# A change to a kernel

A Trainium2 kernel in raw Bass. Each change is traced through the code before it is run; then its result is given, and at the end why.

## The inputs

From the reference program:

~~~python
D_MODEL = 1024
BATCH = 1
SEQ = 512
DEPTH = 2
CHUNK = 64
LEFT_CHUNKS = 8
BAND_CHUNKS = LEFT_CHUNKS + 1
BAND_LEN = BAND_CHUNKS * CHUNK
HEAD_DIM = 64
MIX_A_WIDTH = D_MODEL // 2
MIX_B_WIDTH = D_MODEL - MIX_A_WIDTH
A_HEADS = MIX_A_WIDTH // HEAD_DIM
MAX_REL = 2 * CHUNK
SSM_GROUP = 16
SSM_GROUPS = MIX_B_WIDTH // SSM_GROUP
SSM_STATE = 64
DT_MIN = 1e-3
DT_MAX = 1e-1
C_WIDTH = D_MODEL
C_HEADS = C_WIDTH // HEAD_DIM
SB_BLOCK = 128
D_FF = -(-8 * D_MODEL // (3 * 256)) * 256
DEEPNORM_ALPHA = (2 * DEPTH) ** 0.25
DEEPNORM_BETA = (8 * DEPTH) ** -0.25
LN_EPS = 1e-5
N_EVEN = (DEPTH + 1) // 2
N_ODD = DEPTH // 2
EVEN_IN = 3 * MIX_A_WIDTH + MIX_B_WIDTH
ODD_IN = 3 * C_WIDTH
kernel_name = "hybrid_chunkattn_s5_stickbreak_deepnorm"
~~~

The reference program's inputs, by name, type and shape:

~~~text
x: float32 [1, 512, 1024]
even_w_in: float32 [1, 1024, 2048]
even_rel_bias: float32 [1, 8, 257]
ssm_lambda_re: float32 [1, 32, 64]
ssm_lambda_im: float32 [1, 32, 64]
ssm_b_re: float32 [1, 32, 64, 16]
ssm_b_im: float32 [1, 32, 64, 16]
ssm_c_re: float32 [1, 32, 16, 64]
ssm_c_im: float32 [1, 32, 16, 64]
ssm_d: float32 [1, 32, 16]
ssm_log_dt: float32 [1, 32]
ssm_glu_w: float32 [1, 512, 512]
ssm_glu_b: float32 [1, 512]
even_w_out: float32 [1, 1024, 1024]
odd_w_in: float32 [1, 1024, 3072]
odd_w_out: float32 [1, 1024, 1024]
ffn_w1: float32 [2, 1024, 2816]
ffn_w3: float32 [2, 1024, 2816]
ffn_w2: float32 [2, 2816, 1024]
ln_mix_g: float32 [2, 1024]
ln_mix_b: float32 [2, 1024]
ln_ffn_g: float32 [2, 1024]
ln_ffn_b: float32 [2, 1024]
~~~

## The kernel

This version passes the check below. Parts that the changes do not touch are left out, as marked.

~~~python
import math
from contextlib import ExitStack
import numpy as np
import concourse.bass as bass
from concourse import mybir
P = 128
D = 1024
S = 512
KT = D // P
NT = S // P
DFF = 2816
FT = DFF // P
WA = 512
AT = WA // P
HD = 64
A_HEADS = WA // HD
C_HEADS = D // HD
CHUNK = 64
MAX_REL = 2 * CHUNK
NREL = 2 * MAX_REL + 1
G, GI, PS = 32, 16, 64
PAIRS = G // 2
GQ = G // AT
PQ = PAIRS // AT
L = P // GI
NC = S // L
ALPHA = 4.0 ** 0.25
EPS = 1e-5
QSCALE = HD ** -0.5
MASKED = -1e30
WB = 1024
RAW = 3
WS = 5
TAIL = 4
ALU = mybir.AluOpType
ACT = mybir.ActivationFunctionType
F32 = mybir.dt.float32
F32R = mybir.dt.float32r
AX = mybir.AxisListType
# ... lines 40 to 42 left out
ROUNDER = 1.5 * 2.0 ** 23
PI_BELOW = 3.1415925
HEAD_PAIRS = C_HEADS // 2
PIECE = (((3, 0),), ((2, 0), (0, 384)), ((1, 0),))
PIECE_W = (512, 512, 256)
PIECES = 3 * HEAD_PAIRS
def build(nc, x, even_w_in, rel, lam_re, lam_im, b_re, b_im, c_re, c_im, d_skip, log_dt, glu_w, glu_b,
          even_w_out, odd_w_in, odd_w_out, w1, w3, w2, ln_mix_g, ln_mix_b, ln_ffn_g, ln_ffn_b, out):
    blocks = []
    def feature_tile(w, c0):
        blocks.append(w[:, c0:c0 + P].rearrange("(k p) n -> p k n", p=P))
    def row_tiles(w, r0, c0, cols):
        n = WB // cols
        blocks.append(w[r0:r0 + n * P, c0:c0 + cols].rearrange("(k p) n -> p k n", p=P))
# ... lines 57 to 65 left out
    GLU = len(blocks)
    for b in range(2):
        blocks.append(glu_w[0][:, b * 256:(b + 1) * 256].rearrange("(k p) n -> p k n", p=P))
    EOUT = len(blocks)
    for k in range(KT):
        row_tiles(ewo, k * P, 0, D)
    FFN = [len(blocks), 0]
    def ffn_blocks(layer):
        FFN[layer] = len(blocks)
        for m in range(FT):
            feature_tile(w1[layer], m * P)
            feature_tile(w3[layer], m * P)
        for k in range(FT):
            row_tiles(w2[layer], k * P, 0, D)
    ffn_blocks(0)
    OV = len(blocks)
    for k in range(KT):
        row_tiles(owi, k * P, 2 * D, D)
    OQK = len(blocks)
# ... lines 85 to 87 left out
    OOUT = len(blocks)
# ... lines 89 to 91 left out
    NBLK = len(blocks)
    ctx = ExitStack()
    with ctx:
        base = 16512
        fence = ctx.enter_context(nc.sbuf_tensor("fence", [P, (229344 - base) // 4], F32))
        at = [base]
        def put(name, shape, dt=F32, off=None):
            o = at[0] if off is None else off
            t = nc.alloc_sbuf_tensor_at(name, shape, dt, offset=o)
            size = (4 * int(np.prod(shape[1:])) + 31) // 32 * 32
            if off is None:
                at[0] += size
            return t, o + size
        def fixed(name, shape, dt=F32):
            return put(name, shape, dt)[0]
        raw = fixed("raw", [P, RAW, WB])
        whi = fixed("whi", [P, WS, WB], F32R)
# ... lines 109 to 129 left out
        def even(name, shape, dt=F32):
            t, e[0] = put(name, shape, dt, e[0])
            assert e[0] <= arena_end, (name, e[0] - arena_end)
            return t
        pt = even("pt", [P, NT, S])
        bias = even("bias", [P, 2, S])
# ... lines 136 to 194 left out
        ps = ctx.enter_context(nc.psum_tensor("ps", [P, 8, S], F32))
        psf = ps[:].rearrange("p b n -> p (b n)")
        u_dram = nc.dram_tensor("u_scratch", (AT, P, S), F32, kind="Internal").ap()
        y_dram = nc.dram_tensor("y_scratch", (AT, P, S), F32, kind="Internal").ap()
        rel_dram = nc.dram_tensor("rel_scratch", (A_HEADS, 5 * P), F32, kind="Internal").ap()
        def sem(name):
            return ctx.enter_context(nc.semaphore(name))
# ... lines 202 to 230 left out
            sem(n) for n in ("y_gelu", "y_hi", "y_ready", "glu_done", "glu_sig", "ob_ready", "ob_hi", "mix_b"))
        acc_done, var_ready, std_ready, rstd_ready, scaled, h_ready, h_last, lnp_landed, h_landed = (
            sem(n) for n in ("acc_done", "var_ready", "std_ready", "rstd_ready", "scaled", "h_ready", "h_last",
                             "lnp_landed", "h_landed"))
        silu_ready, g_ready, g_hi, g_lo = (sem(n) for n in ("silu_ready", "g_ready", "g_hi", "g_lo"))
        ov_out, qk_hi, qk_out = sem("ov_out"), sem("qk_hi"), sem("qk_out")
        z_done, beta_ready, keep_ready, k_ready, w_ready, wt_done, wt_act, wt_dve, opv_done, o_out, newest_ready = (
            sem(n) for n in ("z_done", "beta_ready", "keep_ready", "k_ready", "w_ready", "wt_done", "wt_act",
                             "wt_dve", "opv_done", "o_out", "newest_ready"))
        omix_hi, omix = sem("omix_hi"), sem("omix")
        early_done, early_added = sem("early_done"), sem("early_added")
        dve_self, act_self = sem("dve_self"), sem("act_self")
        out_stored = sem("out_stored")
        ITEMS = [(hd, i) for hd in range(A_HEADS) for i in range(NT)]
        TICKS = len(ITEMS) + NT - 1
        STEPS = 5
        TOEP = 16 * L * 2
        PERIOD = 7
        SSM_BANK = (7, 5)
        def ssm_steps(n):
            after = [(n // PERIOD - 1, 4)] if n % PERIOD == 0 else []
            now = [(n // PERIOD, n % PERIOD)] if n % PERIOD < 4 else []
            return [(q, st) for q, st in after + now if 0 <= q < AT]
        def ssm_read(q, st):
            k = STEPS * q + st
            return ssm_out[k % 2], k // 2 + 1
        X_USED = 24
        def qk_of(n):
            return n // 4 + 2 if n % 4 == 3 and n // 4 + 2 < 2 * AT else None
        EARLY_K = KT // 2
        MIX_AT = {20: range(EARLY_K), 22: (4, 5), 23: (6,)}
        EARLY_AT = {n: (2 * (n - 21), 2 * (n - 21) + 1) for n in range(21, 25)}
        EARLY = [(t, half) for t in range(NT) for half in range(2)]
        LEAD = 2
        def oqk_runs(n):
            p, r = divmod(n + 1, 3)
            runs = (((2 * p + 2, 0, 5),), ((2 * p + 2, 5, 8), (2 * p + 3, 0, 3)), ((2 * p + 3, 3, 8),))[r]
            return [run for run in runs if run[0] < 2 * KT]
        def oqk_ends(n):
            return [m for m, _, end in oqk_runs(n) if end == KT]
        def piece_cols(t, w):
            return t[:, 0:2 * w].rearrange("p (h x) -> p h x", h=2)
        def z_of(n):
            return ps[:, 2 * (n % 2):2 * (n % 2) + 2, 0:PIECE_W[n % 3]]
        def segments_upto(n):
            return sum(2 * len(PIECE[i % 3]) for i in range(n))
        def turned_out_by(n):
            return (wt_act, n // 3 + 1) if n % 3 == 1 else (wt_dve, n // 3 * 2 + (1 if n % 3 == 0 else 2))
        def qk_bank(n):
            return 7 if n == 1 else 6
        block = ctx.enter_context(nc.Block())
        @block.sync
        def _(sp_):
            eng = nc.sync
            issued = [0]
            def weights_upto(n):
                while issued[0] < min(n, NBLK):
                    b = issued[0]
                    if b >= RAW:
                        sp_.wait_ge(w_lo, b - RAW + 1)
                    src = blocks[b]
                    dst = raw[:, b % RAW, :].rearrange("p (k n) -> p k n", k=src.shape[1])
                    eng.dma_start(dst, src).then_inc(w_landed[b % RAW], 16)
                    issued[0] += 1
            xt = x[0].rearrange("(t p) d -> t p d", p=P)
            eng.dma_start(pl[:, 7, :], lam_re[0].rearrange("(a b) p -> a (b p)", b=2)).then_inc(lam_landed, 16)
            eng.dma_start(pl[:, 8, :], lam_im[0].rearrange("(a b) p -> a (b p)", b=2)).then_inc(lam_landed, 16)
            eng.dma_start(dt2[:], log_dt[0].rearrange("(a b) -> a b", b=2)).then_inc(lam_landed, 16)
            eng.dma_start(h[:, 0, :], xt[0]).then_inc(x_landed[0], 16)
            weights_upto(1)
            for t in range(1, NT):
                eng.dma_start(h[:, t, :], xt[t]).then_inc(x_landed[t], 16)
            weights_upto(2)
            eng.dma_start(bnr[:], b_re[0].rearrange("(a b) p i -> (b p) a i", b=2)).then_inc(b_landed, 16)
            eng.dma_start(bni[:], b_im[0].rearrange("(a b) p i -> (b p) a i", b=2)).then_inc(b_landed, 16)
            for dst, src in ((cdr, c_re), (cdi, c_im)):
                for dup in range(2):
                    eng.dma_start(dst[:, :, dup, :], src[0].rearrange("(t g) j p -> (g j) t p", g=GQ)).then_inc(
                        c_landed, 16)
            eng.dma_start(reltab[:], rel[0]).then_inc(rel_landed, 16)
            for b in range(2):
                eng.dma_start(dd[b * GI:(b + 1) * GI], d_skip[0].rearrange("(a b) j -> b a j", b=2)[b]
                              .partition_broadcast(GI)).then_inc(d_landed, 16)
            eng.dma_start(glub[:], glu_b[0].rearrange("(t p) -> p t", p=P), allow_slow_non_contiguous=True).then_inc(glub_landed, 16)
            weights_upto(5)
            for q in range(AT):
                weights_upto(q + 7)
                sp_.wait_ge(proj_out, q + 1)
                eng.dma_start(u_dram[q], uP[:].rearrange("p s c -> p (s c)")).then_inc(u_stored, 16)
                sp_.wait_ge(u_stored, 16 * (q + 1))
                src = u_dram[q].rearrange("(g i) (s c) -> s i g c", g=GQ, s=L)
                for s in range(L):
                    r = L - 1 - s
                    eng.dma_start(u8[GI * r:GI * (r + 1), q], src[s]).then_inc(u_landed[q], 16)
            def load_bias(hd):
                if hd >= 2:
                    sp_.wait_ge(s_biased, NT * (hd - 1))
                src = bass.AP(rel_dram.tensor, hd * 5 * P, [[1, P], [1, S]])
                eng.dma_start(bias[:, hd % 2, :], src).then_inc(bias_landed[hd % 2], 16)
# ... lines 330 to 357 left out
            for n in range(TICKS):
                if qk_of(n) is not None:
                    weights_upto(2 * AT + qk_of(n) + 7)
                if n % NT == 1 and 0 < n // NT < A_HEADS - 1:
                    load_bias(n // NT + 1)
                ssm_moves(ssm_steps(n))
            def load_norm(n):
                for i, p in enumerate([(ln_mix_g, ln_mix_b), (ln_ffn_g, ln_ffn_b)][n % 2]):
                    eng.dma_start(lnp[:, i, :], p[n // 2].partition_broadcast(P)).then_inc(lnp_landed, 16)
# ... lines 367 to 390 left out
        def _(pool):
# ... lines 392 to 406 left out
            def lower_upto(n):
                while split[0] < min(n, NBLK):
                    b = split[0]
                    pool.wait_ge(w_hi, b + 1)
                    eng.tensor_tensor(wlo[:, b % WS, :], raw[:, b % RAW, :], whi[:, b % WS, :].bitcast(F32),
                                      ALU.subtract).then_inc(w_lo, 1)
                    split[0] += 1
            own = [0]
            def link(ins):
                own[0] += 1
                ins.then_inc(pool_self, 1)
                pool.wait_ge(pool_self, own[0])
            def sum_of_products(o_, a, b, c, d, op, signal, value):
                n = int(np.prod(o_.shape[1:]))
                t0, t1 = (gt[:, k, 0:n].rearrange("p (a b c) -> p a b c", b=o_.shape[2], c=GI) for k in range(2))
                eng.tensor_tensor(t0, a, b, ALU.mult).then_inc(pool_self, 1)
                own[0] += 1
                link(eng.tensor_tensor(t1, c, d, ALU.mult))
                eng.tensor_tensor(o_, t0, t1, op).then_inc(signal, 1)
                pool.wait_ge(signal, value)
            def build_in(q):
                if q:
                    pool.wait_ge(ssm_done, STEPS * (q - 1) + 2)
                pq = slice(q * PQ, (q + 1) * PQ)
                sh = (P, PQ, L, GI)
                b_r = bbr[:, pq].unsqueeze(2).broadcast_to(sh)
                b_i = bbi[:, pq].unsqueeze(2).broadcast_to(sh)
                a_r, a_i = (pw[:, k, pq, 0:L].unsqueeze(3).broadcast_to(sh) for k in range(2))
                sum_of_products(wnr[:], b_r, a_r, b_i, a_i, ALU.subtract, wn_ready, 2 * q + 1)
                sum_of_products(wni[:], b_r, a_i, b_i, a_r, ALU.add, wn_ready, 2 * q + 2)
# ... lines 437 to 457 left out
            for n in range(TICKS):
                if n % PERIOD == 2 and n // PERIOD + 1 < AT:
                    build_in(n // PERIOD + 1)
                if n and n % PERIOD == 0 and n // PERIOD < AT:
                    build_out(n // PERIOD)
                if qk_of(n) is not None:
                    lower_upto(2 * AT + qk_of(n) + 5)
            def norm(n, f):
                lower_upto(f + 1)
                for t in range(NT - 1):
                    if t == NT - 2:
                        lower_upto(f + 2)
                    pool.wait_ge(scaled, (NT - 1) * n + t + 1)
                    if t == 0:
                        pool.wait_ge(lnp_landed, 32 * (n + 1))
                    eng.tensor_tensor(h[:, t, :], h[:, t, :], lnp[:, 1, :], ALU.add).then_inc(h_ready, 1)
# ... lines 474 to 476 left out
            for n in range(PIECES):
                for m in oqk_ends(n):
                    lower_upto(min(OQK + m + WS + 1, OOUT + WS))
            lower_upto(OOUT + WS)
            norm(2, FFN[1])
            norm(3, NBLK)
        @block.scalar
        def _(act):
# ... lines 485 to 487 left out
            def upper_upto(n):
                while rounded[0] <= min(n, NBLK - 1):
                    b = rounded[0]
                    act.wait_ge(w_landed[b % RAW], 16 * (b // RAW + 1))
                    if b >= WS:
                        act.wait_ge(w_used, b - WS + 1)
                    eng.copy(whi[:, b % WS, :], raw[:, b % RAW, :]).then_inc(w_hi, 1)
                    rounded[0] += 1
            def link(ins):
                own[0] += 1
                ins.then_inc(act_self, 1)
                act.wait_ge(act_self, own[0])
            def upper_x(n, t):
                act.wait_ge(turned, NT * n + t + 1)
                eng.copy(xhi[:, :, t * P:(t + 1) * P],
                         psf[:, 2 * t * S:2 * (t + 1) * S].rearrange("p (k n) -> p k n", k=KT)).then_inc(x_hi, 1)
# ... lines 504 to 537 left out
            def ssm_outs(steps):
                for q, s in steps:
                    k = STEPS * q + s
                    bank = ps[:, SSM_BANK[k % 2], :]
                    if s in (0, 1):
                        act.wait_ge(ssm_done, k + 1)
                        eng.copy((winr, wini)[s][:].rearrange("p a n -> p (a n)"), bank).then_inc(ssm_out[k % 2], 1)
                    if s == 4:
                        act.wait_ge(ssm_done, k + 1)
                        if q:
                            act.wait_ge(y_stored, 16 * q)
                        eng.copy(y8[:].rearrange("p g c -> p (g c)"), bank).then_inc(ssm_out[k % 2], 1)
            def qk_out(n):
                if n % 2 == 0:
                    project_out(AT + n, qT[:, n // 2, :].rearrange("p (t n) -> p t n", n=P)[:, :, ::-1], QSCALE)
                else:
                    project_out(AT + n, kT[:, n // 2, :])
# ... lines 555 to 557 left out
            for n in range(2):
                upper_upto(2 * AT + n + 4)
                qk_out(n)
            def softmax_exp(n):
                w = (ITEMS[n][1] + 1) * P
                act.wait_ge(s_negmax, n + 1)
                eng.activation(sc[:, n % 3, 0:w], sc[:, n % 3, 0:w], ACT.Exp, bias=sm[:, n % 3, 1:2],
                               accum_out=sm[:, n % 3, 2:3]).then_inc(s_exp, 1)
            def turned_out(n):
                hd, i = ITEMS[n]
                act.wait_ge(pt_done, n + 1)
                if hd and i == 0:
                    act.wait_ge(pv_done, hd)
                eng.copy(pt[:, 0:i + 1, i * P:(i + 1) * P],
                         ps[:, 2 + n % 2, 0:(i + 1) * P].rearrange("p (j n) -> p j n", n=P)[:, :, ::-1]).then_inc(
                             pt_out, 1)
            def pair_keep(j):
                act.wait_ge(pv_done, 2 * j + 2)
                if j == 0:
                    act.wait_ge(u_stored, 16 * AT)
                    act.wait_ge(bd_ready, 4)
                eng.copy(kept[:, j, :], ps[:, 6, :]).then_inc(ao_kept, 1)
            def pair_upper(j):
                if j < 2:
                    act.wait_ge(ao_kept, j + 1)
                else:
                    act.wait_ge(pv_done, 2 * j + 2)
                act.wait_ge(w_used, GLU)
                eng.copy(xhi[:, j, :], kept[:, j, :] if j < 2 else ps[:, 6, :]).then_inc(ao_hi, 1)
# ... lines 587 to 593 left out
            for n in range(TICKS):
# ... lines 595 to 599 left out
                if qk_of(n) is not None:
                    qk_out(qk_of(n))
                    upper_upto(2 * AT + qk_of(n) + 5)
                if n in (10, 18):
# ... lines 604 to 630 left out
            def norm(n, f):
                def std(t):
                    act.wait_ge(var_ready, NT * n + t + 1)
                    eng.activation(lns[:, t, 1:2], lns[:, t, 0:1], ACT.Sqrt).then_inc(std_ready, 1)
                for t in range(NT - 1):
                    if n < 3 and t == 2:
                        upper_x(n + 1, 0)
                        upper_x(n + 1, 1)
# ... lines 639 to 647 left out
            def product(first, nk):
                for k in range(nk):
                    upper_upto(first + k)
# ... lines 651 to 661 left out
                    eng.copy(ghi[:, m, :], gt[:, m % 2, :]).then_inc(g_hi, 1)
                product(f + 2 * FT, FT)
            product(EOUT, KT)
            upper_upto(FFN[0])
            norm(0, FFN[0])
            ffn(0)
            upper_upto(OV)
            norm(1, OV)
            product(OV, KT)
            upper_upto(OQK + 3)
            act.wait_ge(w_used, OV + KT)
            for t in (3, 0, 1, 2):
                eng.copy(ov[:, t, :], psf[:, 2 * t * S:2 * (t + 1) * S]).then_inc(ov_out, 1)
            def stick_gates(n):
                w = PIECE_W[n % 3]
                act.wait_ge(z_done, n + 1)
                if n >= 2:
                    act.wait_ge(k_ready, segments_upto(n - 1))
                eng.activation(piece_cols(keep[:, n % 2], w), z_of(n), ACT.Sigmoid, scale=-1.0).then_inc(keep_ready, 1)
                if n >= 2:
                    act.wait_ge(w_ready, n - 1)
                eng.activation(piece_cols(beta[:, n % 2], w), z_of(n), ACT.Sigmoid).then_inc(beta_ready, 1)
            def weights_out(n):
                act.wait_ge(wt_done, n + 1)
                act.wait_ge(opv_done, n // 3)
                for i, x0 in PIECE[n % 3]:
                    ins = eng.copy(wT[:, :, 0:i + 1, i * P:(i + 1) * P],
                                   ps[:, 4:6, x0:x0 + (i + 1) * P].rearrange("p h (j x) -> p h j x", x=P))
                ins.then_inc(wt_act, 1)
            def oqk_outs(n):
                act.wait_ge(w_used, OQK + n + 1)
                if n >= 4 and n % 2 == 0:
                    act.wait_ge(z_done, 3 * (n // 2 - 1))
                hi = oqk_hi[:, n // 2 % 2, n % 2, :]
                if n % 2 == 0:
                    eng.mul(hi, ps[:, qk_bank(n), :], QSCALE).then_inc(qk_hi, 1)
                else:
                    eng.copy(hi, ps[:, qk_bank(n), :]).then_inc(qk_hi, 1)
            def pair_out(j):
                act.wait_ge(opv_done, j + 1)
                eng.copy(oatt[:, j, :], ps[:, 7, :]).then_inc(o_out, 1)
            def mix_upper(j):
                act.wait_ge(o_out, j + 1)
                act.wait_ge(w_used, OOUT)
                eng.copy(xhi[:, j, :], oatt[:, j, :]).then_inc(omix_hi, 1)
            for n in range(LEAD):
                upper_upto(OQK + n + 4)
                oqk_outs(n)
            for n in range(-1, PIECES + 1):
                if n + 1 < PIECES:
                    stick_gates(n + 1)
                if n >= 5 and n % 3 == 2:
                    pair_out((n - 5) // 3)
                for m in oqk_ends(n):
                    oqk_outs(m)
                    upper_upto(min(OQK + m + WS, OOUT + WS - 1))
                for j in MIX_AT.get(n, ()):
                    mix_upper(j)
                if n > 0 and (n - 1) % 3 == 1:
                    weights_out(n - 1)
            upper_upto(OOUT + 6)
            pair_out(KT - 1)
            mix_upper(KT - 1)
            upper_upto(OOUT + 7)
            upper_upto(FFN[1])
            norm(2, FFN[1])
            ffn(1)
            norm(3, NBLK)
        @block.vector
        def _(dve):
            eng = nc.vector
            own = [0]
            def count(ins):
                own[0] += 1
                ins.then_inc(dve_self, 1)
            def settle():
                dve.wait_ge(dve_self, own[0])
            def link(ins):
                count(ins)
                settle()
            def tt(o_, a, b, op):
                return eng.tensor_tensor(o_, a, b, op)
            def lower_x(n, t):
                dve.wait_ge(x_hi, NT * n + t + 1)
                cols = slice(t * P, (t + 1) * P)
                tt(xlo[:, :, cols], psf[:, 2 * t * S:2 * (t + 1) * S].rearrange("p (k n) -> p k n", k=KT),
                   xhi[:, :, cols].bitcast(F32), ALU.subtract).then_inc(x_ready, 1)
            def products4(a_r, a_i, b_r, b_i, n, shape):
                v4 = [t[:, 0:n] if len(shape) == 1 else
                      t[:, 0:n].rearrange("p (a b) -> p a b", b=shape[-1]) if len(shape) == 2 else
                      t[:, 0:n].rearrange("p (a b c) -> p a b c", b=shape[-2], c=shape[-1]) for t in t4]
                for o_, (a, b) in zip(v4, ((a_r, b_r), (a_i, b_i), (a_r, b_i), (a_i, b_r))):
                    count(tt(o_, a, b, ALU.mult))
                settle()
                return v4
            def cmul(o_r, o_i, a_r, a_i, b_r, b_i, n, shape):
                v4 = products4(a_r, a_i, b_r, b_i, n, shape)
                count(tt(o_r, v4[0], v4[1], ALU.subtract))
                count(tt(o_i, v4[2], v4[3], ALU.add))
                settle()
            AR, AI, FR, FI, M8, CS, SN, LR, LI, M, MAG, TH, RS, RC, A, B, C_, D_ = range(18)
            dve.wait_ge(lam_landed, 48)
            dve.wait_ge(dt_ready, 1)
            dtb = dt2[:].unsqueeze(2).broadcast_to((PAIRS, 2, PS))
            def q_(i):
                return pl[:, i, :]
            def q2(i):
                return pl[:, i, :].rearrange("a (b p) -> a b p", b=2)
            tt(q2(M), q2(LR), dtb, ALU.mult).then_inc(m_ready, 1)
            link(tt(q2(TH), q2(LI), dtb, ALU.mult))
            link(eng.tensor_scalar(q_(A), q_(TH), 1 / (2 * math.pi), ROUNDER, ALU.mult, ALU.add))
            link(eng.tensor_scalar(q_(A), q_(A), ROUNDER, None, ALU.subtract))
            for part in (TWO_PI_1, TWO_PI_2, TWO_PI_3):
                link(eng.scalar_tensor_tensor(out=q_(TH), in0=q_(A), scalar=-part, in1=q_(TH),
                                              op0=ALU.mult, op1=ALU.add))
            link(eng.tensor_scalar(q_(RS), q_(TH), PI_BELOW, -PI_BELOW, ALU.min, ALU.max))
            link(eng.tensor_scalar(q_(RC), q_(RS), -1.0, None, ALU.mult))
            link(tt(q_(RC), q_(RC), q_(RS), ALU.min))
            eng.tensor_scalar(q_(RC), q_(RC), math.pi / 2, None, ALU.add).then_inc(arg_ready, 1)
            for t in range(NT):
# ... lines 782 to 829 left out
            def wide(i, n):
                return par[:, i, :].unsqueeze(2).broadcast_to((P, PAIRS, n))
            dve.wait_ge(b_landed, 32)
            cmul(bbr[:], bbi[:], bnr[:], bni[:], wide(FR, GI), wide(FI, GI), PAIRS * GI, (PAIRS, GI))
# ... lines 834 to 858 left out
            while n < NC:
# ... lines 860 to 862 left out
                for lo in range(0, n, 16):
                    w = min(n, 16)
                    cmul(phr[:, :, n + lo:n + lo + w], phi[:, :, n + lo:n + lo + w], phr[:, :, lo:lo + w],
                         phi[:, :, lo:lo + w], a[0].unsqueeze(2).broadcast_to((P, PAIRS, w)),
# ... lines 867 to 869 left out
            def rotate(q, part):
# ... lines 871 to 873 left out
                def flat(t):
                    return t[:].rearrange("p a c -> p (a c)")
                if part == 0:
                    count(eng.tensor_copy(decay[:, :, 1:], par[:, M8, pq].unsqueeze(2).broadcast_to((P, PQ, NC - 1))))
# ... lines 878 to 896 left out
            def ssm_vector(n):
                for q, s in ssm_steps(n):
                    k = STEPS * q + s
                    if s == 3:
# ... lines 901 to 906 left out
                        tt(gk[:, :, 0, :], gk[:, :, 0, :], dd[:, q * PQ:(q + 1) * PQ, :],
                           ALU.add).then_inc(gk_ready, 1)
                if n // PERIOD < AT and 2 <= n % PERIOD <= 4:
                    rotate(n // PERIOD, n % PERIOD - 2)
            dve.wait_ge(const_ready, 6)
# ... lines 912 to 924 left out
            def normalised(n):
                w = (ITEMS[n][1] + 1) * P
                dve.wait_ge(s_exp, n + 1)
                link(eng.reciprocal(sm[:, n % 3, 3:4], sm[:, n % 3, 2:3]))
                eng.tensor_scalar(sc[:, n % 3, 0:w], sc[:, n % 3, 0:w], sm[:, n % 3, 3:4], None,
                                  ALU.mult).then_inc(p_ready, 1)
            def pair_lower(j):
                dve.wait_ge(ao_hi, j + 1)
                tt(xlo[:, j, :], kept[:, j, :] if j < 2 else ps[:, 6, :], xhi[:, j, :].bitcast(F32), ALU.subtract).then_inc(ao_out, 1)
# ... lines 934 to 954 left out
            def norm(n):
                dve.wait_ge(lnp_landed, 32 * (n + 1))
                def statistics(t):
                    if t < NT - 1:
                        dve.wait_ge(acc_done, (NT - 1) * n + t + 1)
                    else:
                        dve.wait_ge(w_used, (EOUT + KT, FFN[0] + 3 * FT, OOUT + KT, FFN[1] + 3 * FT)[n])
                    link(eng.scalar_tensor_tensor(out=h[:, t, :], in0=h[:, t, :], scalar=1.0 if n == 2 else ALPHA,
                                                  in1=psf[:, 2 * t * S:2 * (t + 1) * S], op0=ALU.mult, op1=ALU.add))
                    for c in range(2):
                        count(eng.bn_stats(stats[:, t, c, :], h[:, t, c * S:(c + 1) * S]))
                    settle()
                    link(eng.bn_aggr(mv[:, t, :], stats[:, t].rearrange("p a b -> p (a b)")))
                    eng.tensor_scalar(lns[:, t, 0:1], mv[:, t, 1:2], EPS, None, ALU.add).then_inc(var_ready, 1)
                def centre(t):
                    link(eng.scalar_tensor_tensor(out=h[:, t, :], in0=h[:, t, :], scalar=mv[:, t, 0:1],
                                                  in1=lnp[:, 0, :], op0=ALU.subtract, op1=ALU.mult))
                    dve.wait_ge(std_ready, NT * n + t + 1)
                    if t < NT - 1:
                        eng.reciprocal(lns[:, t, 2:3], lns[:, t, 1:2]).then_inc(rstd_ready, 1)
                    else:
                        link(eng.reciprocal(lns[:, t, 2:3], lns[:, t, 1:2]))
                        eng.scalar_tensor_tensor(out=h[:, t, :], in0=h[:, t, :], scalar=lns[:, t, 2:3],
                                                 in1=lnp[:, 1, :], op0=ALU.mult, op1=ALU.add).then_inc(h_last, 1)
                for t in range(NT):
                    statistics(t)
                    centre(t)
                    if n < 3 and 1 <= t <= 2:
                        lower_x(n + 1, t - 1)
                if n < 3:
                    lower_x(n + 1, 2)
                    lower_x(n + 1, 3)
            def ffn(layer):
                for m in range(FT):
                    c = layer * FT + m
                    dve.wait_ge(silu_ready, c + 1)
                    dve.wait_ge(w_used, FFN[layer] + 2 * m + 2)
                    if m >= 2:
                        dve.wait_ge(g_lo, c - 1)
                    tt(gt[:, m % 2, :], ps[:, 2 * (m % 2) + 1, :], sg[:, m % 2, :], ALU.mult).then_inc(g_ready, 1)
                    dve.wait_ge(g_hi, c + 1)
                    tt(glo[:, m, :], gt[:, m % 2, :], ghi[:, m, :].bitcast(F32), ALU.subtract).then_inc(g_lo, 1)
# ... lines 997 to 1000 left out
            def stick_weights(n):
# ... lines 1002 to 1006 left out
                for head in range(2):
                    for i, x0 in PIECE[n % 3]:
                        width = (i + 1) * P
                        a = head * w + x0
                        z = min(a + width, 2 * S - 1)
                        eng.tensor_tensor_scan(part[:, a:z][:, ::-1], gate[:, a + 1:z + 1][:, ::-1],
                                               newest[:, S - width:S - width + z - a][:, ::-1], 0.0, ALU.mult,
# ... lines 1014 to 1017 left out
            def weights_out(n):
                dve.wait_ge(wt_done, n + 1)
                if n >= 3:
                    dve.wait_ge(opv_done, n // 3)
                for i, x0 in PIECE[n % 3]:
                    eng.tensor_copy(wT[:, :, 0:i + 1, i * P:(i + 1) * P],
                                    ps[:, 4:6, x0:x0 + (i + 1) * P].rearrange("p h (j x) -> p h j x", x=P)
                                    ).then_inc(wt_dve, 1)
            def qk_lower(n):
                dve.wait_ge(qk_hi, n + 1)
                hi = oqk_hi[:, n // 2 % 2, n % 2, :].bitcast(F32)
                lo = oqk_lo[:, n // 2 % 2, n % 2, :]
                eng.scalar_tensor_tensor(out=lo, in0=ps[:, qk_bank(n), :], scalar=QSCALE if n % 2 == 0 else 1.0, in1=hi,
                                         op0=ALU.mult, op1=ALU.subtract).then_inc(qk_out, 1)
            for n in range(LEAD):
                qk_lower(n)
            def mix_lower(j):
                dve.wait_ge(omix_hi, j + 1)
                tt(xlo[:, j, :], oatt[:, j, :], xhi[:, j, :].bitcast(F32), ALU.subtract).then_inc(omix, 1)
            def early_add(i):
                t, half = EARLY[i]
                c = slice(half * S, (half + 1) * S)
                if i < len(EARLY) - 1:
                    dve.wait_ge(early_done, i + 1)
                else:
                    dve.wait_ge(w_used, OOUT + EARLY_K)
                eng.scalar_tensor_tensor(out=h[:, t, c], in0=h[:, t, c], scalar=ALPHA, in1=ps[:, 6, :], op0=ALU.mult,
                                         op1=ALU.add).then_inc(early_added, 1)
# ... lines 1046 to 1049 left out
            for n in range(-1, PIECES + 1):
# ... lines 1051 to 1057 left out
                if early:
                    early_add(early[0])
                if n > 0 and (n - 1) % 3 != 1:
                    weights_out(n - 1)
                if early:
# ... lines 1063 to 1069 left out
        def _(pe):
            eng = nc.tensor
            def three(o_, w_hi_, w_lo_, x_hi_, x_lo_, start, stop):
                eng.matmul(o_, w_hi_, x_hi_, start=start, stop=False)
                eng.matmul(o_, w_hi_, x_lo_, start=False, stop=False)
                return eng.matmul(o_, w_lo_, x_hi_, start=False, stop=stop)
            def feature_major(b, o_, hi, lo, nk=KT, col=0, cols=P, ready=None):
                pe.wait_ge(w_lo, b + 1)
                wh = whi[:, b % WS, :].rearrange("p (k n) -> p k n", k=nk)
                wl = wlo[:, b % WS, :].rearrange("p (k n) -> p k n", k=nk)
                c = slice(col, col + P)
                for k in range(nk):
                    if ready:
                        ready(k)
                    mm = three(o_, wh[:, k, c], wl[:, k, c], hi[:, k, :], lo[:, k, :], k == 0, k == nk - 1)
                return mm
            def token_rows(b, k, r, width, hi, lo, t, bank, n_half, start, stop):
                c = slice(t * P, (t + 1) * P)
                for half in range(n_half):
                    w = slice(r * width + half * S, r * width + half * S + S)
                    o_ = ps[:, bank + half, :]
                    eng.matmul(o_, hi[:, k, c], whi[:, b % WS, w], start=start, stop=False)
                    eng.matmul(o_, hi[:, k, c], wlo[:, b % WS, w], start=False, stop=False)
                    mm = eng.matmul(o_, lo[:, k, c], whi[:, b % WS, w], start=False, stop=stop)
                return mm
            def turn(n, t):
                for k in range(KT):
                    mm = eng.transpose(psf[:, 2 * t * S + k * P:2 * t * S + (k + 1) * P],
                                       h[:, t, k * P:(k + 1) * P], ident[:])
                mm.then_inc(turned, 1)
            def turn_normed(n, t):
                if t < NT - 1:
                    pe.wait_ge(h_ready, (NT - 1) * (n - 1) + t + 1)
                else:
                    pe.wait_ge(h_last, n)
                turn(n, t)
            def token_major(first, nk, hi, lo, norm_n, ready=None, order=(0, 1, 2, 3), before=None, k0=0):
                for k in range(k0, nk - TAIL):
# ... lines 1108 to 1110 left out
                    for t in order:
                        if k == 0 and before:
                            before(t)
                        mm = token_rows(first + k, k, 0, D, hi, lo, t, 2 * t, 2, k == k0, False)
                    mm.then_inc(w_used, 1)
                for t in range(NT):
                    for k in range(nk - TAIL, nk):
                        if t == 0:
                            pe.wait_ge(w_lo, first + k + 1)
                            if ready:
                                ready(k)
                        if k == k0 and before:
                            before(t)
                        mm = token_rows(first + k, k, 0, D, hi, lo, t, 2 * t, 2, k == k0, k == nk - 1)
                        if t == NT - 1 and k < nk - 1:
                            mm.then_inc(w_used, 1)
                        if t >= 2 and k == nk - TAIL + 1 and norm_n < 3:
                            turn_normed(norm_n + 1, t - 2)
                    if t < NT - 1:
                        mm.then_inc(acc_done, 1)
                mm.then_inc(w_used, 1)
                return mm
            pe.wait_ge(const_ready, 6)
            for t in range(NT):
# ... lines 1135 to 1137 left out
            def project(n, b):
                if n >= 2:
                    pe.wait_ge(proj_out, n - 1)
                mm = feature_major(b, ps[:, 4 + n % 2, :], xhi, xlo)
                mm.then_inc(w_used, 1)
# ... lines 1143 to 1164 left out
            def qk_part(n, part):
                b = 2 * AT + n
                if part == 0:
                    pe.wait_ge(proj_out, 3 if n == 0 else AT + n if n > 1 else 1)
                    pe.wait_ge(w_lo, b + 1)
                for k in (2 * part, 2 * part + 1):
                    c = slice(k * P, (k + 1) * P)
                    mm = three(ps[:, 6 if n == 1 else 4, :], whi[:, b % WS, c], wlo[:, b % WS, c], xhi[:, k, :],
                               xlo[:, k, :], k == 0, k == KT - 1)
                if part == 3:
                    mm.then_inc(w_used, 1)
# ... lines 1176 to 1226 left out
            def scores(n):
                hd, i = ITEMS[n]
                rows = slice((hd % 2) * HD, (hd % 2 + 1) * HD)
                if i == 0 and hd % 2 == 0:
                    pe.wait_ge(proj_out, AT + hd + 2)
                if n >= 2:
                    pe.wait_ge(s_biased, n - 1)
                eng.matmul(ps[:, n % 2, 0:(i + 1) * P], qT[rows, hd // 2, i * P:(i + 1) * P],
                           kT[rows, hd // 2, 0:(i + 1) * P], start=True, stop=True).then_inc(s_done, 1)
            def turn_probs(n):
                hd, i = ITEMS[n]
                pe.wait_ge(p_ready, n + 1)
                if n >= 2:
                    pe.wait_ge(pt_out, n - 1)
                for j in range(i + 1):
                    mm = eng.transpose(ps[:, 2 + n % 2, j * P:(j + 1) * P], sc[:, n % 3, j * P:(j + 1) * P], ident[:])
                mm.then_inc(pt_done, 1)
            def head_out(hd):
                rows = slice((hd % 2) * HD, (hd % 2 + 1) * HD)
                pe.wait_ge(pt_out, NT * (hd + 1))
                if hd in (2, 4):
                    pe.wait_ge(ao_kept, hd // 2)
                if hd == 6:
                    pe.wait_ge(ao_out, hd // 2)
                for j in range(NT):
                    mm = eng.matmul(ps[rows, 6, j * P:S], v[:, j, hd * HD:(hd + 1) * HD], pt[:, j, j * P:S],
                                    start=(j == 0), stop=(j == NT - 1))
                mm.then_inc(pv_done, 1)
            for n in range(TICKS):
                if n < len(ITEMS):
                    scores(n)
                if n >= 6 and n % NT == 2:
                    head_out((n - 6) // NT)
                if 0 <= n - 2 < len(ITEMS):
# ... lines 1261 to 1264 left out
            def y_is_ready(k):
                pe.wait_ge(y_ready, k + 1)
# ... lines 1267 to 1274 left out
            def mix_ready(k):
                if k >= AT:
                    pe.wait_ge(mix_b, k - AT + 1)
            def glu_banks_read(t):
                if t == 2:
                    pe.wait_ge(glu_sig, AT)
            token_major(EOUT, KT, xhi, xlo, 0, mix_ready, (0, 1, 3, 2), glu_banks_read)
            def overlapped(n, parts):
                pe.wait_ge(x_ready, NT * n + 2)
                for i, part in enumerate(parts):
                    part(0)
                    if i in (1, 2):
                        turn_normed(n, i + 1)
                pe.wait_ge(x_ready, NT * (n + 1))
                for part in parts:
                    part(1)
            def ffn(layer):
                f = FFN[layer]
                def half_unit(m, part):
                    b = f + 2 * m + part
                    wh = whi[:, b % WS, :].rearrange("p (k n) -> p k n", k=KT)
                    wl = wlo[:, b % WS, :].rearrange("p (k n) -> p k n", k=KT)
                    def run(half):
                        c = slice(half * 2 * P, (half + 1) * 2 * P)
                        if half == 0:
                            pe.wait_ge(w_lo, b + 1)
                        for k in range(KT):
                            mm = three(ps[:, 2 * m + part, c], wh[:, k], wl[:, k], xhi[:, k, c], xlo[:, k, c],
                                       k == 0, k == KT - 1)
                        if half:
                            mm.then_inc(w_used, 1)
                    return run
                overlapped(2 * layer + 1, [half_unit(m, part) for m in range(2) for part in range(2)])
                for m in range(2, FT):
                    c = layer * FT + m
                    for part in range(2):
                        b = f + 2 * m + part
                        if part == 0:
                            pe.wait_ge(g_ready, c - 1)
                        mm = feature_major(b, ps[:, 2 * (m % 2) + part, :], xhi, xlo)
                        mm.then_inc(w_used, 1)
                def ready(k):
                    pe.wait_ge(g_lo, layer * FT + k + 1)
                def before(t):
                    if t == 0:
                        pe.wait_ge(g_ready, (layer + 1) * FT)
                token_major(f + 2 * FT, FT, ghi, glo, 2 * layer + 1, ready, order=(2, 3, 0, 1), before=before)
            ffn(0)
            def v_part(k):
                def run(half):
                    if half == 0:
                        pe.wait_ge(w_lo, OV + k + 1)
                    for t in (2 * half, 2 * half + 1):
                        mm = token_rows(OV + k, k, 0, D, xhi, xlo, t, 2 * t, 2, k == 0, k == KT - 1)
                    if half:
                        mm.then_inc(w_used, 1)
                return run
            overlapped(2, [v_part(k) for k in range(KT // 2)])
            for k in range(KT // 2, KT):
                for half in range(2):
                    v_part(k)(half)
            def oqk(n, k0=0, k1=KT):
                b = OQK + n
                if k0 == 0:
                    if n > 1:
                        pe.wait_ge(qk_out, n if n > 2 else 1)
                    else:
                        pe.wait_ge(ov_out, 1)
                    pe.wait_ge(w_lo, b + 1)
                wh = whi[:, b % WS, :].rearrange("p (k n) -> p k n", k=KT)
                wl = wlo[:, b % WS, :].rearrange("p (k n) -> p k n", k=KT)
                for k in range(k0, k1):
                    mm = three(ps[:, qk_bank(n), :], wh[:, k], wl[:, k], xhi[:, k, :], xlo[:, k, :], k == 0,
                               k == KT - 1)
                if k1 == KT:
                    mm.then_inc(w_used, 1)
            def pair_rows(head):
                return slice(head * HD, (head + 1) * HD)
            def stick_scores(n):
                p = n // 3
                if n % 3 == 0:
                    pe.wait_ge(qk_out, 2 * p + 2)
                if n >= 2:
                    pe.wait_ge(beta_ready, n - 1)
                for i, x0 in PIECE[n % 3]:
                    queries, keys = slice(i * P, (i + 1) * P), slice(0, (i + 1) * P)
                    for turn_, (q_, k_) in enumerate(((oqk_hi, oqk_hi), (oqk_hi, oqk_lo), (oqk_lo, oqk_hi))):
                        for head in range(2):
                            rows = pair_rows(head)
                            mm = eng.matmul(ps[:, 2 * (n % 2) + head, x0:x0 + (i + 1) * P], q_[rows, p % 2, 0, queries],
                                            k_[rows, p % 2, 1, keys], start=turn_ == 0, stop=turn_ == 2)
                mm.then_inc(z_done, 1)
            def stick_turn(n):
                w = PIECE_W[n % 3]
                pe.wait_ge(w_ready, n + 1)
                if n:
                    pe.wait_ge(*turned_out_by(n - 1))
                for head in range(2):
                    for x0 in range(0, w, P):
                        mm = eng.transpose(ps[:, 4 + head, x0:x0 + P], wq[:, n % 2, head * w + x0:head * w + x0 + P],
                                           ident[:])
                mm.then_inc(wt_done, 1)
            def stick_out(p):
                pe.wait_ge(*turned_out_by(3 * p + 1))
                pe.wait_ge(*turned_out_by(3 * p + 2))
                if p:
                    pe.wait_ge(o_out, p)
                for j in range(NT):
                    for head in range(2):
                        hd = 2 * p + head
                        mm = eng.matmul(ps[pair_rows(head), 7, j * P:S], ov[:, j, hd * HD:(hd + 1) * HD],
                                        wT[:, head, j, j * P:S], start=(j == 0), stop=(j == NT - 1))
                mm.then_inc(opv_done, 1)
            def early_part(i):
                t, half = EARLY[i]
                if i:
                    pe.wait_ge(early_added, i)
                else:
                    pe.wait_ge(omix, EARLY_K)
                    pe.wait_ge(qk_out, 2 * KT)
                for k in range(EARLY_K):
                    b = OOUT + k
                    if i == 0:
                        pe.wait_ge(w_lo, b + 1)
                    c, w = slice(t * P, (t + 1) * P), slice(half * S, (half + 1) * S)
                    eng.matmul(ps[:, 6, :], xhi[:, k, c], whi[:, b % WS, w], start=k == 0, stop=False)
                    eng.matmul(ps[:, 6, :], xhi[:, k, c], wlo[:, b % WS, w], start=False, stop=False)
                    mm = eng.matmul(ps[:, 6, :], xlo[:, k, c], whi[:, b % WS, w], start=False,
                                    stop=k == EARLY_K - 1)
                    if i == len(EARLY) - 1 and k < EARLY_K - 1:
                        mm.then_inc(w_used, 1)
                mm.then_inc(w_used if i == len(EARLY) - 1 else early_done, 1)
            for n in range(LEAD):
                oqk(n)
            pe.wait_ge(ov_out, NT)
            for n in range(-1, PIECES + 1):
                if n + 1 < PIECES:
                    stick_scores(n + 1)
                runs = oqk_runs(n)
                early = EARLY_AT.get(n, ())
                if runs:
                    oqk(*runs[0])
                if early:
                    early_part(early[0])
                if n >= 4 and n % 3 == 1:
                    stick_out((n - 4) // 3)
                if 0 <= n - 1 < PIECES:
                    stick_turn(n - 1)
                if runs[1:]:
                    oqk(*runs[1])
                if early:
                    early_part(early[1])
            def mixed_rows(t, k):
                return token_rows(OOUT + k, k, 0, D, xhi, xlo, t, 2 * t, 2, k == EARLY_K, k == KT - 1)
            for k in range(EARLY_K, KT - 1):
                pe.wait_ge(omix, k + 1)
# ... lines 1431 to 1441 left out
            pe.wait_ge(early_added, len(EARLY))
            pe.wait_ge(o_out, HEAD_PAIRS)
            for t in range(2, NT):
                for k in range(EARLY_K, KT):
# ... lines 1446 to 1453 left out
_INS = ["x", "even_w_in", "even_rel_bias", "ssm_lambda_re", "ssm_lambda_im", "ssm_b_re", "ssm_b_im", "ssm_c_re",
        "ssm_c_im", "ssm_d", "ssm_log_dt", "ssm_glu_w", "ssm_glu_b", "even_w_out", "odd_w_in", "odd_w_out",
        "ffn_w1", "ffn_w3", "ffn_w2", "ln_mix_g", "ln_mix_b", "ln_ffn_g", "ln_ffn_b"]
def kernel(**inputs):
# ... lines 1458 to 1461 left out
    for name in _INS:
        a = np.ascontiguousarray(inputs[name])
        arrays[f"in_{name}"] = a
        args.append(nc.dram_tensor(f"in_{name}", a.shape, mybir.dt.from_np(a.dtype), kind="ExternalInput").ap())
    out = nc.dram_tensor("out", (1, S, D), F32, kind="ExternalOutput").ap()
    build(nc, *args, out)
    r = _run(nc, [arrays], core_ids=[0])
    return r.results[0]["out"]
~~~

## The check

Each version is built for the chip and then run in the instruction-level simulator with its race detector on. The run must end, and the outputs must be finite and agree with the reference within bounds. A version can fail by a data race, a semaphore race, a deadlock, NaN or inf, wrong values, a read of memory that it has not written, or a refusal by the build. The simulator fills memory that was never written with NaN and refuses most reads of bytes that still belong to an earlier tile.

## Change 1, to the kernel above

~~~diff
--- before.py
+++ after.py
@@ -277,7 +277,7 @@
         def turned_out_by(n):
             return (wt_act, n // 3 + 1) if n % 3 == 1 else (wt_dve, n // 3 * 2 + (1 if n % 3 == 0 else 2))
         def qk_bank(n):
-            return 7 if n == 1 else 6
+            return 7 - n % 2
         block = ctx.enter_context(nc.Block())
         @block.sync
         def _(sp_):
@@ -708,10 +708,10 @@
                 upper_upto(OQK + n + 4)
                 oqk_outs(n)
             for n in range(-1, PIECES + 1):
+                if n >= 5 and n % 3 == 2:
+                    pair_out((n - 5) // 3)
                 if n + 1 < PIECES:
                     stick_gates(n + 1)
-                if n >= 5 and n % 3 == 2:
-                    pair_out((n - 5) // 3)
                 for m in oqk_ends(n):
                     oqk_outs(m)
                     upper_upto(min(OQK + m + WS, OOUT + WS - 1))
@@ -1337,7 +1337,9 @@
                 b = OQK + n
                 if k0 == 0:
                     if n > 1:
-                        pe.wait_ge(qk_out, n if n > 2 else 1)
+                        pe.wait_ge(qk_out, n - 1)
+                        if n % 2 == 0 and n > 2:
+                            pe.wait_ge(o_out, n // 2 - 1)
                     else:
                         pe.wait_ge(ov_out, 1)
                     pe.wait_ge(w_lo, b + 1)
@@ -1377,6 +1379,7 @@
             def stick_out(p):
                 pe.wait_ge(*turned_out_by(3 * p + 1))
                 pe.wait_ge(*turned_out_by(3 * p + 2))
+                pe.wait_ge(qk_out, min(2 * p + 5, 2 * KT))
                 if p:
                     pe.wait_ge(o_out, p)
                 for j in range(NT):
~~~

### Trace

1. Hunks in order.
 - `qk_bank`: even n now uses PSUM bank 7 and odd n bank 6 (before, n=1 used 7 and all others 6).
 - ACT main loop: `pair_out((n - 5) // 3)` moves ahead of `stick_gates(n + 1)`; it touches `opv_done`, `o_out`, bank 7 and `oatt`.
 - PE `oqk`: the wait for n>1 becomes `qk_out >= n-1`, and even n>2 also gains `o_out >= n//2 - 1`.
 - PE `stick_out`: gains `qk_out >= min(2*p+5, 16)`.

2. Who uses banks 6 and 7 at the start? `ov` is copied out with `for t in (3, 0, 1, 2)`, and t=3 covers banks 6 and 7. `oqk(0)` (bank 7) and `oqk(1)` (bank 6) both wait `ov_out >= 1`, which is that first copy. Swapping the two banks between n=0 and n=1 changes nothing there.

3. Is reuse of one bank by successive `oqk` ordered? `oqk(2)` (bank 7) waits `qk_out >= 1`, which is `qk_lower(0)`, itself after `dve.wait_ge(qk_hi, n + 1)`. So both readers of n=0 have finished. `oqk(3)` (bank 6) waits `qk_out >= 2`, covering n=1. In general n-1 counts the lowers of 0..n-2, so the last user of the same parity is covered. `early_part(0)` on bank 6 waits `qk_out >= 2 * KT` = 16, so all the projections have been read.

4. Does the moved `pair_out` hold ACT up wrongly? At ACT n=5 it waits `opv_done >= 1`, which comes from `stick_out(0)` in PE iteration 4. Before that, PE issues `stick_scores(5)`, which needs `beta_ready >= 4`, that is gates 0..3, made by ACT iteration 2. `stick_out(0)` needs `turned_out_by(1)` = (`wt_act`, 1), from ACT iteration 2, and `turned_out_by(2)` = (`wt_dve`, 2), on DVE. None of these needs `stick_gates(6)`, so the move alone makes no cycle on the ACT side.

5. `stick_out` wait: for p=0 it needs `qk_out >= 5`, so `qk_lower(4)`. `oqk_ends` gives m=4 at n=3, since divmod(4,3) = (1,1) and the runs are (4,5,8),(5,0,3). PE therefore finishes `oqk(4)` in iteration 3, before `stick_out(0)` in iteration 4. ACT runs `oqk_outs(4)` in its iteration 3, where it waits `z_done >= 3`. At the last pair, p=7, the min gives 16, which is the total. This wait can be met provided PE reaches it.

6. New wait in `oqk`: can `o_out` reach its value in time? The PE placements are:
 - n=-1: `oqk(2,0,5)`
 - n=0: `oqk(2,5,8)`, then `oqk(3,0,3)`
 - n=1: `oqk(3,3,8)`
 - n=2: divmod(3,3) = (1,0), giving `oqk(4,0,5)`

 With n=4 inside `oqk` and k0=0, `if n % 2 == 0 and n > 2` is true, and the wait is `o_out >= 4//2 - 1` = 1.

7. Who raises `o_out` to 1? The printed incrementer is ACT's `eng.copy(oatt[:, j, :], ps[:, 7, :]).then_inc(o_out, 1)`, after `act.wait_ge(opv_done, j + 1)`. `opv_done` is raised only by `mm.then_inc(opv_done, 1)` in `stick_out`. That call is guarded by `if n >= 4 and n % 3 == 1`, so `stick_out(0)` is issued first in PE iteration 4. PE stands at the wait in iteration 2 and its own stream holds `stick_out(0)` two iterations later. The Trainium skill's overview page gives each engine one instruction stream with its own program counter. TensorE's queue may pull only weight loads ahead and runs matmuls in program order, so nothing later on PE can release it.

8. Could another increment of `o_out` be in unprinted lines? The final `pe.wait_ge(o_out, HEAD_PAIRS)` counts 8, and the eight `pair_out` calls (j=0..6 in the loop, then KT-1) give exactly 8. `stick_out(p)` with `o_out >= p` matches one per pair. No printed line raises it earlier.

9. A middle and the last trip. `oqk(6)` in iteration 5 wants `o_out >= 2`, while only `stick_out(0)` has been issued; `stick_out(1)` is in iteration 7. `oqk(14)`, in iteration 17, wants 6, while `stick_out(4)` was the latest, in iteration 16. The count is one pair too high at every even n from 4 on.

10. Do the other engines stall too? ACT stops at n=3 in `oqk_outs(4)`, waiting `w_used` for `oqk(4)`, if not sooner for scores. DVE stops too. No engine can move PE.

11. Up to this stop the bank reuse is ordered (steps 2 and 3), so no race is seen earlier. The stall is certain on every schedule: PE waits for `o_out` 1, which waits for `stick_out(0)` behind it on PE. The forecast is a deadlock.

Verdict before the run: it deadlocks (chance of passing: 3 in 100).

### Result

The version deadlocked.

~~~text
DeadlockException: Deadlock detected!
simulate(): machine quiescent with 19 timeline(s) still parked — deadlock:
  core 0 I-1106: parked on SemWait { wait: SyncWait { sync_type: semaphore, id: 103, ant_name: Some("w_hi"), wait_mode: sem_ge_imm, wait_value: Some(110), wait_reg: None }, receive_overhead_ns: 35 }
  core 0 I-2060: parked on SemWait { wait: SyncWait { sync_type: semaphore, id: 198, ant_name: Some("wt_done"), wait_mode: sem_ge_imm, wait_value: Some(2), wait_reg: None }, receive_overhead_ns: 4 }
  core 0 I-3633: parked on SemWait { wait: SyncWait { sync_type: semaphore, id: 198, ant_name: Some("wt_done"), wait_mode: sem_ge_imm, wait_value: Some(2), wait_reg: None }, receive_overhead_ns: 7 }
[cut]
~~~

## Trying a fix

Steps 7 and 9 found it: the wait is one pair too high. Both `wt_done` 2 parks need `stick_turn(1)`, behind `oqk(4)` in PE iteration 2. Before even `oqk(n)`, the last `stick_out` is pair `n // 2 - 3`, so the count must be `n // 2 - 2`.

~~~diff
--- before.py
+++ after.py
@@ -1339,6 +1339,6 @@
                     if n > 1:
                         pe.wait_ge(qk_out, n - 1)
-                        if n % 2 == 0 and n > 2:
-                            pe.wait_ge(o_out, n // 2 - 1)
+                        if n % 2 == 0 and n > 4:
+                            pe.wait_ge(o_out, n // 2 - 2)
                     else:
                         pe.wait_ge(ov_out, 1)
~~~

`oqk(6)` in PE iteration 5 now wants `o_out` 1, from `stick_out(0)` in iteration 4 and the moved `pair_out(0)` at the head of ACT iteration 5. The same spacing holds through `oqk(14)`. Bank 7 stays ordered: the copy precedes each even projection, and `stick_out` waits for that projection's lower. The remaining risk is the left-out DVE order of `qk_lower`, though the kernel's old `oqk` wait was stricter, so a second deadlock looks unlikely. Chance of passing: 92 in 100.

The patched version passed the check.

The pass confirms that a count of `n // 2 - 2` from `oqk(6)` on can be met and that the race detector reports no race; the patched version was not run on a chip. It cures the fault: the count still covers the pair that last used bank 7, and the change keeps its bank split, moved `pair_out` and new waits, save the `o_out` wait at `oqk(4)`, before which no pair has used bank 7. No run tested those hunks alone. The forecast's worry about the order of `qk_lower` rested on left-out lines.

## Why change 1 failed

An engine's in-order stream cannot wait for a count that only a later instruction of that stream leads to. The deadlock comes from the placement of `oqk_runs(n)` against `if n >= 4 and n % 3 == 1`. Before the change, even projections from 2 on stayed in bank 6 and needed no `o_out` wait.

A chip would hang too (not run): the Trainium skill's page on debugging hangs lists unsatisfiable semaphore waits as a cause.

The trace in hindsight. The forecast was right, by the right cause. Steps 6 and 7 decided it, and step 9 gave the size of the slip.

Step 10 is false where it says "ACT stops at n=3 in `oqk_outs(4)`". ACT stops at n=2, in `weights_out(1)`, because `stick_turn(1)` comes after the stuck `oqk(4,0,5)`.

Step 8 inferred by count that left-out lines raise no `o_out`; the deadlock bears out that none raises it in time.

To carry over. When a change adds or raises a semaphore wait in an engine's in-order stream, write out the place in that stream of the wait and of the instruction whose completion leads to the needed count, for each trip where the guard opens; if the count cannot be reached without an instruction that comes later in the same stream, it deadlocks.
